# A change to a kernel

A Trainium2 kernel in raw Bass. Each change is traced through the code before it is run; then its result is given, and at the end why.

## The inputs

From the reference program:

~~~python
D_MODEL = 1024
BATCH = 1
SEQ = 256
DEPTH = 2
HEAD_DIM = 64
A_HEADS = 4
IDX_HEADS = 8
IDX_DIM = 64
DSA_TOPK_MAX = 256
DSA_IDX_SCALE = (IDX_HEADS ** -0.5) * (IDX_DIM ** -0.5)
B_HEADS = 4
MOBA_BLOCK = 256
MOBA_TOPK = 3
MOBA_Q_CHUNK = 64
C_HEADS = 8
Q_BLOCK = 128
D_FF = 2816
ROPE_THETA = 10000.0
RMS_EPS = 1e-6
A_WIDTH = A_HEADS * HEAD_DIM
B_WIDTH = B_HEADS * HEAD_DIM
C_WIDTH = C_HEADS * HEAD_DIM
MIX_WIDTH = A_WIDTH + B_WIDTH + C_WIDTH
IN_SIZES = (A_WIDTH, HEAD_DIM, HEAD_DIM, IDX_HEADS * IDX_DIM, IDX_DIM, IDX_HEADS,
            B_WIDTH, B_WIDTH, B_WIDTH,
            C_WIDTH, C_WIDTH, C_WIDTH, C_HEADS, C_WIDTH)
IN_WIDTH = sum(IN_SIZES)
POOL_WIDTH = 512
POOL_WINDOWS = (2, 4, 8, 16)
POOL_GROUPS = len(POOL_WINDOWS)
POOL_GROUP_DIM = POOL_WIDTH // POOL_GROUPS
GLA_HEADS = 4
GLA_DK = 64
GLA_DV = 128
GLA_KEY_WIDTH = GLA_HEADS * GLA_DK
GLA_VAL_WIDTH = GLA_HEADS * GLA_DV
GLA_GATE_RANK = 16
GLA_GATE_TAU = 16.0
GLA_CHUNK = 64
MLA_HEADS = 8
def setup_inputs(seed=0):
    out = dict(first_inputs(seed))
    for name, value in second_inputs(seed + 1).items():
        if name != "x":
            out[name + "_2"] = value
    return out
def setup_inputs(seed=0):
    import zlib
    import numpy as np
    out = dict(_drawn_inputs(seed))
    spreads = {}
    factors = {'a_q_norm': 3.562,
     'a_k_norm': 3.149,
     'b_q_norm': 3.802,
     'b_k_norm': 4.117,
     'c_q_norm': 3.568,
     'c_k_norm': 3.326,
     'norm_post_mix_2': 2.733,
     'norm_post_ffn_2': 3.663,
     'pool_scale_2': 3.296,
     'gla_norm_2': 5.078,
     'mla_q_norm_2': 8.0,
     'mla_kv_norm_2': 8.0}
    for name, (base, spread) in spreads.items():
        noise = np.random.default_rng([zlib.crc32(name.encode()), seed]).standard_normal(out[name].shape)
        drawn = base * np.exp(spread * noise) if base else spread * noise
        out[name] = __import__('jax').numpy.asarray(drawn.astype(out[name].dtype))
    for name, factor in factors.items():
        out[name] = (out[name] * factor).astype(out[name].dtype)
    return out
~~~

## The kernel

This version passes the check below. Parts that the changes do not touch are left out, as marked.

~~~python
from contextlib import ExitStack
import math
import numpy as np
import concourse.bass as bass
from concourse import mybir
F32 = mybir.dt.float32
F32R = mybir.dt.float32r
BF16 = mybir.dt.bfloat16
I32 = mybir.dt.int32
U32 = mybir.dt.uint32
ALU = mybir.AluOpType
ACT = mybir.ActivationFunctionType
AX_X = mybir.AxisListType.X
P = 128
SEQ, D, DEPTH = 256, 1024, 2
TT = SEQ // P
KC = D // P
F = 2816
STEPS = F // 256
# ... lines 20 to 22 left out
STATS_FFN, STATS_MIX = 6, 0
PART = 2048
# ... lines 25 to 41 left out
WOUT1 = [(0, 512, 4, 4), (512, 512, 4, 4), (0, 1024, 0, 2), (0, 1024, 2, 2)]
# ... lines 43 to 61 left out
    for g, (name, c, n, kc) in enumerate(groups):
# ... lines 63 to 67 left out
WO2 = [(c, 512, k, 4) for k in (0, 4) for c in (0, 512)]
# ... lines 69 to 108 left out
FF = F // P
# ... lines 110 to 117 left out
    parts, stages = [], []
# ... lines 119 to 134 left out
PARTS, STAGES = program_parts()
NP_ = len(PARTS)
# ... lines 137 to 140 left out
H_BEFORE = [KC * r - 4 * sum(t == "mix2" for t, _, _ in STAGES[:r]) + 4 * sum(t == "ff2" for t, _, _ in STAGES[:r]) for r in range(len(STAGES))]
# ... lines 142 to 149 left out
def build(nc, w, out):
    with ExitStack() as ctx:
# ... lines 152 to 156 left out
        hid_hl = nc.alloc_sbuf_tensor_at("hid_hl", [P, FF, 2, SEQ], F32R, offset=arena_at)
        m_hl = nc.alloc_sbuf_tensor_at("m_hl", [P, KC, 2, SEQ], F32R, offset=arena_at + 4 * 13728)
# ... lines 159 to 164 left out
        x_hl = sb("x_hl", [P, KC, 2, SEQ], F32R)
# ... lines 166 to 178 left out
        ps = ctx.enter_context(nc.psum_tensor("ps", [P, 8, 512], F32))
# ... lines 180 to 184 left out
        ones_col = cst("ones")[:, 0:KC]
# ... lines 186 to 192 left out
        const_in, tables_in, gains_in, setup_done = sem("const_in"), sem("tables_in"), sem("gains_in"), sem("setup_done")
# ... lines 194 to 197 left out
        chunk_done, h_ready, xhi_ready, xlo_ready = sem("chunk_done"), sem("h_ready"), sem("xhi_ready"), sem("xlo_ready")
        sq_ready, acc_ready, sum_done, mean_ready = sem("sq_ready"), sem("acc_ready"), sem("sum_done"), sem("mean_ready")
        root_ready, bcast_done = sem("root_ready"), sem("bcast_done")
        gained_ready, sets_clear = sem("gained_ready"), sem("sets_clear")
        up_free, scaled_ready, silu_ready, hid_ready = sem("up_free"), sem("scaled_ready"), sem("silu_ready"), sem("hid_ready")
        hidhi_ready, hidlo_ready = sem("hidhi_ready"), sem("hidlo_ready")
        out_ready, out_done = sem("out_ready"), sem("out_done")
        pT_before = [0, 1, 3, 4, 6, 7, 9, 10, 12]
        S = {n: sem(n) for n in (
            "post_mean", "post_root", "turn_done", "thi_ready", "tlo_ready", "rows_ready", "gmean", "groot",
            "proj_ready", "normed", "rope_ready", "cqk_ready", "qkT_done", "qkT_ready",
            "idx_done", "relu_ready", "idx_used", "mask_ready", "absz_ready", "ln_ready", "logf_ready",
            "cum_done", "aug_ready", "scores_done", "max_ready", "exp_ready", "pT_done", "pT_ready", "o_done",
            "o_ready", "poolT_done", "poolT_ready", "a1T_done", "a1T_ready",
# ... lines 212 to 218 left out
        def view(buf, i):
            _, _, _, kc, _, n = PARTS[i]
# ... lines 221 to 228 left out
        def split_lo(dve, i):
            if i >= NP_:
                return
            dve.wait_ge(high_ready, i + 1)
            s, n = i % RING, n_of(i)
            nc.vector.tensor_tensor(w_lo[:, s, 0:n], raw[:, s, 0:n], w_hi[:, s, 0:n].bitcast(F32),
                                    ALU.subtract).then_inc(low_ready, 1)
# ... lines 236 to 251 left out
        def pair_banks(p):
            return 2 * (p % 3)
        def down_bank(c):
            return (6, 0, 4, 2)[c // 2] + c % 2
# ... lines 256 to 283 left out
        mixed = rows
# ... lines 285 to 301 left out
        eps_ms, rstd, post = stat[:, 2:4], stat[:, 4:6], stat[:, 6:8]
# ... lines 303 to 357 left out
        QK_UNITS = [((12, 13), ("cqk_ready", 1), 0), ((14, 15), ("cqk_ready", 1), 1), ((3, 4), ("rope_ready", 1), 2),
# ... lines 359 to 364 left out
        def _(sp):
            sp.dma_start(h[:, 0:4, :], w["x_t"][:, 0:4, :]).then_inc(x_in[0], 16)
            sp.dma_start(raw[:, 0, 0:1024], w["parts"][0, :, 0:1024]).then_inc(first_in, 16)
            sp.dma_start(h[:, 4:8, :], w["x_t"][:, 4:8, :]).then_inc(x_in[1], 16)
            sp.dma_start(raw[:, 0, 1024:2048], w["parts"][0, :, 1024:2048]).then_inc(raw_in[0], 16)
            for i in range(1, NP_):
                if i >= RING:
                    sp.wait_ge(low_ready, i - RING + 1)
                sp.dma_start(raw[:, i % RING, 0:n_of(i)], w["parts"][i, :, 0:n_of(i)]).then_inc(raw_in[i % RING], 16)
# ... lines 374 to 381 left out
        def matmul3(out_, a_hi, a_lo, b_hi, b_lo, start, stop):
            nc.tensor.matmul(out_, a_hi, b_hi, start=start, stop=False, skip_group_check=True)
            nc.tensor.matmul(out_, a_hi, b_lo, start=False, stop=False, skip_group_check=True)
            return nc.tensor.matmul(out_, a_lo, b_hi, start=False, stop=stop, skip_group_check=True)
# ... lines 386 to 391 stand in the diff
            def part_ready(i):
                pe.wait_ge(low_ready, i + 1)
            def stats_sum(bank):
                pe.wait_ge(acc_ready, due("acc_ready"))
                for t in range(TT):
                    m = nc.tensor.matmul(ps[:, bank, t:t + 1], acc[:, t * P:(t + 1) * P], ones_col[:, 0:1], start=True,
                                         stop=True, skip_group_check=True)
                m.then_inc(sum_done, 1)
            def to_rows(bank, col):
                for t in range(TT):
                    m = nc.tensor.matmul(ps[:, bank, SEQ + t * P:SEQ + (t + 1) * P], col[:, t:t + 1].to_broadcast([P, P]), ident,
                                         start=True, stop=True, skip_group_check=True)
                m.then_inc(bcast_done, 1)
            def ffn(i0, post_norm):
                x0 = due("xlo_ready", KC) - KC
                u0 = due("up_free", 2 * STEPS) - 2 * STEPS
                h0 = due("hidlo_ready", STEPS) - STEPS
                stats_at = 1 if i0 else 2
                for p in range(2 * STEPS):
# ... lines 411 to 417 left out
                    hi, lo = view(w_hi, i), view(w_lo, i)
# ... lines 419 to 428 stand in the diff
                            pe.wait_ge(xlo_ready, x0 + c + 1)
# ... lines 430 to 438 stand in the diff
                    for n, (k0, kc) in enumerate(((0, 8), (8, 8), (16, 6))):
                        i = i0 + 2 * STEPS + 3 * q + n
# ... lines 441 to 451 stand in the diff
                if post_norm:
                    stats_sum(STATS_FFN)
                    pe.wait_ge(root_ready, due("root_ready"))
                    to_rows(STATS_FFN, post)
            def turn(ready, n, src, o=0, bank=0):
                for t in range(TT):
                    pe.wait_ge(*ready[t])
                    for c in range(n):
                        m = nc.tensor.transpose(ps[:, bank + c // 2, (c % 2) * SEQ + t * P:(c % 2) * SEQ + (t + 1) * P],
                                                src[:, t, o + c * P:o + (c + 1) * P], ident)
                        if t == TT - 1 and (c % 2 == 1 or c == n - 1):
                            m.then_inc(S["turn_done"], 1)
            def whole_x(c):
                return x_hi(c), x_lo(c)
            def parts_of(buf):
                return lambda c: (buf[:, c, 0, :], buf[:, c, 1, :])
            def project(i, banks, chunks, o=0, opens=True, closes=True, free=None, ready=None, x=whole_x, between=None):
                part_ready(i)
                if free is not None:
                    pe.wait_ge(*free)
                n_all = PARTS[i][5]
                hi, lo = view(w_hi, i), view(w_lo, i)
                for t in range(TT):
                    if t == 1 and between is not None:
                        between()
                    for c0 in range(0, n_all, 512):
                        n = min(512, n_all - c0)
                        for c in range(chunks):
                            if t == 0 and c0 == 0 and ready is not None and ready(o + c) is not None:
                                pe.wait_ge(*ready(o + c))
# ... lines 482 to 487 left out
            def project_group(i0, parts, m, x0, between=None):
                (g, last), (_, _, c, kc) = groups_of(parts)[m], parts[m]
                free = (S["proj_ready"], g - 1) if g >= 2 and c == 0 else None
                ready = None
# ... lines 492 to 498 stand in the diff
                hi, lo = view(w_hi, i), view(w_lo, i)
# ... lines 500 to 513 stand in the diff
                        nc.tensor.matmul(mixer_out(c), hs[0], m_hi, start=m == 0 and k == 0, stop=False, skip_group_check=True)
                        nc.tensor.matmul(mixer_out(c), hs[0], m_lo, start=False, stop=False, skip_group_check=True)
                        mm = nc.tensor.matmul(mixer_out(c), hs[1], m_hi, start=False, stop=last and k == kc - 1, skip_group_check=True)
                    if last and n < n_all // P - 1:
                        mm.then_inc(chunk_done, 1)
                mm.then_inc(part_used, 1)
# ... lines 520 to 536 left out
            def batch_turn(batches, i):
                pe.wait_ge(S["exp_ready"], 4 * i + 4)
                if i:
                    pe.wait_ge(S["o_ready"], i)
# ... lines 541 to 555 left out
            def mixer1(s, i0):
# ... lines 557 to 561 left out
                def qk_turn(u):
                    blks, ready, bank = QK_UNITS[u]
# ... lines 564 to 582 left out
                def turn_p(i):
                    batch_turn(B1, i)
                def weigh(i):
                    batch_values(B1, i)
# ... lines 587 to 611 left out
                def after_part(m):
# ... lines 613 to 622 left out
                    if m == 8:
# ... lines 624 to 629 left out
                        nc.tensor.matmul(ps[:, 1, P:SEQ], log_f[:, 1, :], cst("upto"), start=False, stop=True,
                                         skip_group_check=True).then_inc(S["cum_done"], 1)
# ... lines 632 to 640 left out
                    if 10 <= m <= 13:
                        scores(m - 9)
                        pe.wait_ge(S["proj_ready"], 5)
                        weigh(m - 10)
                    if m == 14:
                        pe.wait_ge(S["proj_ready"], 7)
# ... lines 647 to 649 left out
                        weigh(4)
# ... lines 651 to 653 left out
                    project_group(i0, WIN1, m, x0, lambda: within_part(m))
                    after_part(m)
# ... lines 656 to 665 stand in the diff
                weigh(6)
# ... lines 667 to 676 stand in the diff
                x0 = due("xlo_ready", KC) - KC
                due("root_ready")
                def a1_turn():
                    pe.wait_ge(S["proj_ready"], 2)
# ... lines 681 to 710 left out
                def gla_att():
# ... lines 712 to 719 left out
                    pe.wait_ge(S["proj_ready"], 6)
# ... lines 721 to 752 left out
                def pool_diff():
                    pe.wait_ge(S["proj_ready"], 10)
                    pe.wait_ge(S["o_ready"], 4)
                    for g in range(4):
# ... lines 757 to 760 left out
                        m = nc.tensor.matmul(ps[:, 2 + g // 2, c + P:c + SEQ], u[:, 1, :], table[:, SEQ:SEQ + P], start=False, stop=True,
                                             skip_group_check=True)
# ... lines 763 to 830 left out
                for m, (name, _, _, k, kc, g, last) in enumerate(MIX2):
# ... lines 832 to 835 left out
                    if g == 0:
                        ready = lambda c: (xlo_ready, x0 + c + 1)
                    elif name == "w_mla_uq_2":
                        x, ready = parts_of(c_hl), lambda c: (S["tlo_ready"], 2)
                    elif name == "w_mla_ukv_2":
                        x, o, ready = parts_of(c_hl), 3, lambda c: (S["tlo_ready"], 3)
                    elif name == "w_a_2":
                        x, ready = parts_of(y_hl), lambda c: (S["tlo_ready"], 6 + c // 2)
                    elif name == "w_b_2":
                        x, o = parts_of(y_hl), 4
                    elif name == "w_c_2":
                        x, ready = whole_x, lambda c: (S["tlo_ready"], 8 + c // 2)
                    project(i0 + m, pair_bank(g), kc, o, k == 0, last, free, ready, x, lambda: within_part(m))
                    after_part(m)
                def merged_x(c):
                    return (x_hi(4 + c), x_lo(4 + c)) if c < 4 else (y_hl[:, c, 0, :], y_hl[:, c, 1, :])
# ... lines 852 to 858 stand in the diff
                stats_sum(STATS_MIX)
                pe.wait_ge(root_ready, due("root_ready"))
                to_rows(STATS_MIX, post)
            def warm_up(n):
                for _ in range(n):
                    nc.tensor.matmul(ps[:, 7, :], unsel[:, 0, 0:P], unsel[:, :, :].rearrange("p a b -> p (a b)"), start=True, stop=True,
                                     skip_group_check=True)
# ... lines 866 to 879 left out
        def _(act):
            due = Due()
            def next_x(s, c, wait=True):
                if wait:
                    act.wait_ge(h_ready, due("h_ready"))
                nc.scalar.activation(x_hi(c), h[:, c, :], ACT.Copy, scale=gains[:, s, c:c + 1]).then_inc(xhi_ready, 1)
            def square(src, c):
# ... lines 887 to 899 stand in the diff
                    return
                for c in range(KC):
                    next_x(s + 1, c, c % 2 == 0)
                for c in range(KC):
                    square(h[:, c, :], c)
            def ffn(s, i0, post_norm):
                due("root_ready")
                for p in range(2 * STEPS):
                    split_hi(act, i0 + p + 3)
                    if p % 2 == 0:
                        act.wait_ge(scaled_ready, due("scaled_ready"))
                        nc.scalar.activation(g_tmp, g_tmp, ACT.Silu).then_inc(silu_ready, 1)
                    else:
                        act.wait_ge(hid_ready, due("hid_ready"))
                        nc.scalar.copy(hid_hl[:, p - 1:p + 1, 0, :], u_tmp.rearrange("p (f n) -> p f n", f=2)).then_inc(hidhi_ready, 1)
# ... lines 915 to 918 left out
                for q in range(KC // 2):
                    split_hi(act, i0 + 2 * STEPS + 3 * q + 3)
                    split_hi(act, i0 + 2 * STEPS + 3 * q + 4)
                    for c in (2 * q, 2 * q + 1):
                        if post_norm:
                            act.wait_ge(h_ready, due("h_ready"))
# ... lines 925 to 955 left out
            def evacuate(i0, m):
                (g, last), (c0, n, _, _) = groups_of(WIN1)[m], WIN1[m]
                if not last:
                    return
                act.wait_ge(part_used, i0 + m + 1)
                if g == 0:
                    act.wait_ge(root_ready, due("root_ready"))
                for t in range(TT):
                    e = nc.scalar.activation(proj[:, t, c0:c0 + n], ps[:, 4 + 2 * (g % 2) + t, 0:n], ACT.Copy, scale=rstd[:, t:t + 1])
                e.then_inc(S["proj_ready"], 1)
            def mixer1(s, l, i0):
# ... lines 967 to 975 left out
                def qk_copy(u):
                    blks, _, bank = QK_UNITS[u]
                    n = len(blks) * SEQ
                    act.wait_ge(S["qkT_done"], u + 1)
                    dst = qkT[:, blks[0]:blks[0] + len(blks), :].rearrange("p a b -> p (a b)")
                    if blks[0] >= 12:
                        x = blks[0] // 16
                        e = nc.scalar.activation(dst, ps[:, bank, 0:n], ACT.Copy, scale=c_gain[:, x:x + 1])
                    else:
                        e = nc.scalar.copy(dst, ps[:, bank, 0:n])
                    e.then_inc(S["qkT_ready"], 1)
# ... lines 987 to 1005 left out
                def within_part(m):
# ... lines 1007 to 1018 left out
                    if m == 12:
                        qk_copy(8)
                def after_part(m):
                    last = groups_of(WIN1)[m][1]
                    if m < 9:
# ... lines 1024 to 1030 stand in the diff
                    if m == 5:
                        qk_copy(1)
                    if m == 6:
                        act.wait_ge(S["absz_ready"], 1)
                        nc.scalar.activation(z_ln, z_abs, ACT.Exp, scale=-1.0).then_inc(S["ln_ready"], 1)
                        act.wait_ge(S["ln_ready"], 1)
# ... lines 1037 to 1056 stand in the diff
                        act.wait_ge(S["idx_used"], 8)
                        act.wait_ge(S["proj_ready"], 6)
                        group_squares(B_Q, 512)
                    if m == 13:
                        act.wait_ge(S["proj_ready"], 7)
# ... lines 1062 to 1083 stand in the diff
                split_hi(act, i0 + 21)
            def mixer2(s, l, i0):
# ... lines 1086 to 1089 left out
                def evac(m, logits=ACT.Sigmoid):
                    name, c0, n, _, _, g, _ = MIX2[m]
                    act.wait_ge(part_used, i0 + m + 1)
                    if g == 0:
                        act.wait_ge(root_ready, due("root_ready"))
                    for a, b, func in ((0, G_R, ACT.Copy), (G_R, POOL_U, ACT.Silu), (POOL_U, GATES, ACT.Copy), (GATES, IN2, logits)):
                        a, b = max(a, c0), min(b, c0 + n)
                        if a >= b:
                            continue
                        for t in range(TT):
                            dst = gates[:, t, a - GATES:b - GATES] if a >= GATES else proj2[:, t, a:b]
                            e = nc.scalar.activation(dst, ps[:, 4 + 2 * (g % 2) + t, a - c0:b - c0], func, scale=rstd[:, t:t + 1])
                    e.then_inc(S["proj_ready"], 1)
                def evac_queries(m):
# ... lines 1104 to 1108 left out
                    e.then_inc(S["proj_ready"], 1)
                def evac_keys(m):
                    _, c0, _, _, _, g, _ = MIX2[m]
                    h0 = c0 // P
# ... lines 1113 to 1120 left out
                    e.then_inc(S["proj_ready"], 1)
                def row_squares(c0, n, seen, col):
                    act.wait_ge(S["proj_ready"], seen)
# ... lines 1124 to 1126 left out
                def copy_heads(u, bank):
                    act.wait_ge(S["qkT_done"], u + 1)
                    dst = mla_qT if u < 4 else mla_kT
                    x = 2 * (u % 4)
                    nc.scalar.copy(dst[0:96, x:x + 2, :].rearrange("p a b -> p (a b)"), ps[0:96, bank, :]).then_inc(S["headT_ready"], 1)
# ... lines 1132 to 1155 left out
                def after_part(m):
# ... lines 1157 to 1164 left out
                    if m == 10:
                        for x, dst in enumerate((q_decT, k_invT)):
                            act.wait_ge(S["gT_done"], x + 1)
# ... lines 1168 to 1173 stand in the diff
                    if m == 14:
                        copy_heads(6, 0)
# ... lines 1176 to 1190 left out
                    if m == 19:
                        logits = gates[:, :, 0:512]
                        act.wait_ge(S["proj_ready"], 11)
# ... lines 1194 to 1200 left out
                    if m == 23:
                        turned_hi(mdue, 4, pool_scale, y_hl)
                    if m == 26:
                        turned_hi(mdue, 4, ones_col, x_hl, bank=2)
                    if m == 30:
# ... lines 1206 to 1212 stand in the diff
                    after_part(m)
                i0 += len(MIX2)
                turned_hi(mdue, 4, ones_col, y_hl, o=4, bank=2)
# ... lines 1216 to 1230 left out
            for half in range(2):
# ... lines 1232 to 1235 left out
                nc.scalar.copy(w_hi[:, 0, 1024 * half:1024 * half + 1024],
# ... lines 1237 to 1245 stand in the diff
            nc.scalar.copy(later_bf[:, :], cst("later")).then_inc(setup_done, 1)
# ... lines 1247 to 1258 left out
        def _(dve):
            due = Due()
# ... lines 1261 to 1265 left out
            def inverse_root(mdue, dst, sums_, n):
                nc.vector.tensor_scalar(dst, sums_, 1 / n, EPS, ALU.mult, ALU.add).then_inc(S["gmean"], 1)
                dve.wait_ge(S["groot"], mdue("groot"))
            def next_x_lo(s, c):
                dve.wait_ge(xhi_ready, due("xhi_ready"))
                nc.vector.scalar_tensor_tensor(x_lo(c), h[:, c, :], gains[:, s, c:c + 1], x_hi(c).bitcast(F32), ALU.mult,
                                               ALU.subtract).then_inc(xlo_ready, 1)
            def add_square(c):
                dve.wait_ge(sq_ready, due("sq_ready"))
                if c == 0:
                    return
                m = nc.vector.tensor_tensor(acc, squares[:, 0, :] if c == 1 else acc, squares[:, c, :], ALU.add)
                if c == KC - 1:
                    m.then_inc(acc_ready, 1)
                else:
                    step(m)
            def token_roots(bank):
                dve.wait_ge(sum_done, due("sum_done"))
                step(nc.vector.tensor_scalar(eps_ms, ps[:, bank, 0:TT], EPS / D, EPS * EPS, ALU.mult, ALU.add))
                nc.vector.tensor_scalar(rstd, ps[:, bank, 0:TT], 1 / D, EPS, ALU.mult, ALU.add).then_inc(mean_ready, 1)
            def row_factor(bank):
                dve.wait_ge(bcast_done, due("bcast_done"))
# ... lines 1288 to 1293 stand in the diff
                    nc.vector.scalar_tensor_tensor(post, ps[:, bank, 0:TT], 1 / D, eps_ms, ALU.mult, ALU.add).then_inc(mean_ready, 1)
# ... lines 1295 to 1301 stand in the diff
                    pair = gained[:, 2 * q:2 * q + 2, :]
                    for _ in range(2):
                        dve.wait_ge(gained_ready, due("gained_ready"))
                    step(nc.vector.tensor_tensor(pair, pair, row_b.unsqueeze(1).to_broadcast([P, 2, SEQ]), ALU.mult))
                    nc.vector.tensor_tensor(h[:, 2 * q:2 * q + 2, :], h[:, 2 * q:2 * q + 2, :], pair,
                                            ALU.add).then_inc(out_ready if last else h_ready, 1)
# ... lines 1308 to 1310 left out
                if not last:
                    next_x_lo(s + 1, KC - 2)
# ... lines 1313 to 1325 stand in the diff
                    dve.wait_ge(part_used, i0 + p + 1)
                    b = pair_banks(p)
# ... lines 1328 to 1330 left out
                    elif taken:
                        dve.wait_ge(hidlo_ready, taken)
# ... lines 1333 to 1338 left out
                def hidden(j):
                    dve.wait_ge(up_free, 2 * STEPS * FFN_BEFORE[s] + 2 * j + 2)
                    dve.wait_ge(silu_ready, due("silu_ready"))
                    nc.vector.tensor_tensor(u_tmp, g_tmp, u_tmp, ALU.mult).then_inc(hid_ready, 1)
                def hidden_lo(j):
                    dve.wait_ge(hidhi_ready, due("hidhi_ready"))
                    nc.vector.tensor_tensor(hid_hl[:, 2 * j:2 * j + 2, 1, :], u_tmp.rearrange("p (f n) -> p f n", f=2),
# ... lines 1346 to 1355 stand in the diff
                    split_lo(dve, i0 + 3)
                    both(u_tmp, 1)
                row_factor(STATS_FFN)
                scaled_gate(0)
                split_lo(dve, i0 + 4)
                hidden(0)
                for j in range(1, STEPS):
# ... lines 1363 to 1365 left out
                    split_lo(dve, i0 + 2 * j + 3)
                    both(u_tmp, 2 * j + 1)
                    hidden(j)
                    split_lo(dve, i0 + 2 * j + 4)
                    if s == 0 and j == 1:
                        rope2_angles()
# ... lines 1372 to 1378 stand in the diff
                        t = gained[:, c, :]
                        wait_chunk(dve, s, c)
                        m = nc.vector.tensor_reduce(t, ps[:, b, :].rearrange("p (x n) -> p n x", x=2), AX_X, ALU.add)
                        if post_norm_:
                            m.then_inc(h_ready, 1)
# ... lines 1384 to 1388 left out
                        nc.vector.tensor_tensor(h[:, c, :], h[:, c, :], t, ALU.add).then_inc(h_ready, 1)
# ... lines 1390 to 1415 left out
            def batch_values(batches, i):
# ... lines 1417 to 1420 left out
                nc.vector.tensor_tensor(b["out"].rearrange("p (a b) -> p a b", a=4), ps[:, 2, 0:256].rearrange("p (a b) -> p a b", a=4),
                                        r_inv.unsqueeze(2).to_broadcast([P, 4, 64]), ALU.mult).then_inc(S["o_ready"], 1)
            def mixer1(s, l, i0):
# ... lines 1424 to 1441 left out
                def gain_heads(x, first, n, g):
                    for t in range(TT):
                        src = x[:, t, 64 * first:64 * (first + n)].rearrange("p (h n) -> p h n", n=64)
# ... lines 1445 to 1461 left out
                def top_rounds(n):
                    for _ in range(n):
                        qt, r = rounds.pop(0)
                        nk = (qt + 1) * P
                        src = score[:, qt, 0:nk] if r == 0 else work[:, qt, 0:nk]
                        step(nc.vector.max(top8, src))
                        step(nc.vector.match_replace(work[:, qt, 0:nk], top8, src, NEG))
                        if r == TOPK // 8 - 1:
                            nc.vector.tensor_tensor(unsel[:, qt, 0:nk], work[:, qt, 0:nk], score[:, qt, 0:nk],
                                                    ALU.is_equal).then_inc(S["mask_ready"], 1)
# ... lines 1472 to 1477 left out
                def within_part(m):
# ... lines 1479 to 1483 left out
                        add_index(5)
# ... lines 1485 to 1490 stand in the diff
                    if m == 14:
                        for t in range(TT):
                            dve.wait_ge(S["gate_ready"], t + 1)
# ... lines 1494 to 1500 stand in the diff
                    if m == 5:
# ... lines 1502 to 1545 left out
                split_lo(dve, i0 + 18)
                turned_p(6)
                turned_lo(mdue, 2, ones_col, m_hl, bank=3)
                maxima(7)
                weighed(6)
# ... lines 1551 to 1558 stand in the diff
                    nc.vector.tensor_tensor(h[:, c, :], h[:, c, :], mixer_out(c), ALU.add).then_inc(h_ready, 1)
# ... lines 1560 to 1565 stand in the diff
                dve.wait_ge(tables_in, 16)
                dve.wait_ge(small2_in, 16 * (l + 1))
                dve.wait_ge(sets_clear, MIXERS_BEFORE[s])
                token_roots(STATS_MIX)
                due("root_ready")
# ... lines 1571 to 1583 left out
                def decayed():
                    dve.wait_ge(S["proj_ready"], 3)
# ... lines 1586 to 1607 left out
                def gla_rows():
                    dve.wait_ge(S["go_done"], 2)
                    for par in range(2):
                        if par:
                            dve.wait_ge(S["gosq_ready"], 1)
                        for t in range(TT):
                            dst = gla_o[:, t, :].rearrange("p (c q n) -> p c q n", c=2, q=2)[:, :, par, :]
# ... lines 1615 to 1630 left out
                def branch(n):
# ... lines 1632 to 1635 left out
                    dst = merged[:, :, 512 * m:512 * (m + 1)]
# ... lines 1637 to 1640 left out
                        nc.vector.tensor_tensor(dst, gate, y, ALU.mult).then_inc(S["branch_used"], 1)
# ... lines 1642 to 1644 left out
                        nc.vector.tensor_tensor(dst, dst, gate, ALU.add).then_inc(S["branch_used"], 1)
# ... lines 1646 to 1722 left out
            for half in range(2):
                dve.wait_ge(x_in[half], 16)
                for c in range(4 * half, 4 * half + 4):
                    next_x_lo(0, c)
                dve.wait_ge((first_hi, high_ready)[half], 1)
# ... lines 1728 to 1734 stand in the diff
                if tag == "mix":
                    mixer1(s, l, i0)
                elif tag == "mix2":
# ... lines 1738 to 1741 left out
        def _(pool):
            due = Due()
# ... lines 1744 to 1758 left out
            def token_roots(v):
                pool.wait_ge(mean_ready, due("mean_ready"))
                nc.gpsimd.tensor_tensor(v, v, cst("minus_half").to_broadcast([P, v.shape[1]]), ALU.pow).then_inc(root_ready, 1)
# ... lines 1762 to 1769 left out
            pool.wait_ge(const_in, 16)
            for s, (tag, l, i0) in enumerate(STAGES):
                token_roots(rstd)
                if s and STAGES[s - 1][0] in ("mix", "mix2"):
                    pool.wait_ge(hidlo_ready, STEPS * FFN_BEFORE[s] + 3)
# ... lines 1775 to 1826 left out
def lay_out(inputs):
# ... lines 1828 to 1832 left out
    parts = np.zeros((NP_, P, PART), np.float32)
    for i, (name, l, r0, kc, c0, n) in enumerate(PARTS):
# ... lines 1835 to 1866 left out
~~~

## The check

Each version is built for the chip and then run in the instruction-level simulator with its race detector on. The run must end, and the outputs must be finite and agree with the reference within bounds. A version can fail by a data race, a semaphore race, a deadlock, NaN or inf, wrong values, a read of memory that it has not written, or a refusal by the build. The simulator fills memory that was never written with NaN and refuses most reads of bytes that still belong to an earlier tile.

## Change 1, to the kernel above

~~~diff
--- before.py
+++ after.py
@@ -386,6 +386,12 @@
         def matmul_pair(bank, w_h, w_l, hl, start, stop):
             nc.tensor.matmul(ps[:, bank, :], w_h, hl.rearrange("p x n -> p (x n)"), start=start, stop=False, skip_group_check=True)
             return nc.tensor.matmul(ps[:, bank, 0:SEQ], w_l, hl[:, 0, :], start=False, stop=stop, skip_group_check=True)
+        def matmul_run(bank, kc, w_h, w_l, hl, start, stop):
+            for c in range(kc):
+                nc.tensor.matmul(ps[:, bank, :], w_h(c), hl(c).rearrange("p x n -> p (x n)"), start=start and c == 0, stop=False, skip_group_check=True)
+            for c in range(kc):
+                m = nc.tensor.matmul(ps[:, bank, 0:SEQ], w_l(c), hl(c)[:, 0, :], start=False, stop=stop and c == kc - 1, skip_group_check=True)
+            return m
         @block.tensor
         def _(pe):
             due = Due()
@@ -419,10 +425,18 @@
                     order = [(c, f) for f in range(2) for c in range(KC)]
                     if p == 0:
                         order = [(c, f) for c in range(KC) for f in range(2)]
+                    if p:
+                        order = []
+                        for f in range(2):
+                            if p == stats_at and f == 1:
+                                pe.wait_ge(const_in, 16)
+                                stats_sum(STATS_FFN)
+                            if p == stats_at + 1 and f == 1:
+                                pe.wait_ge(root_ready, due("root_ready"))
+                                to_rows(STATS_FFN, rstd)
+                            m = matmul_run(pair_banks(p) + f, KC, lambda c: hi[:, c, f * P:(f + 1) * P], lambda c: lo[:, c, f * P:(f + 1) * P],
+                                           lambda c: x_hl[:, c, :, :], True, True)
                     for c, f in order:
-                        if p == stats_at and (c, f) == (0, 1):
-                            pe.wait_ge(const_in, 16)
-                            stats_sum(STATS_FFN)
                         if i == 0 and (c, f) == (KC // 2, 0):
                             part_ready(0)
                         if p == 0 and f == 0:
@@ -430,9 +444,6 @@
                         m = matmul_pair(pair_banks(p) + f, hi[:, c, f * P:(f + 1) * P], lo[:, c, f * P:(f + 1) * P],
                                         x_hl[:, c, :, :], c == 0, c == KC - 1)
                     m.then_inc(part_used, 1)
-                    if p == stats_at:
-                        pe.wait_ge(root_ready, due("root_ready"))
-                        to_rows(STATS_FFN, rstd)
                 for q in range(KC // 2):
                     if q == 1:
                         pe.wait_ge(up_free, u0 + 2 * STEPS)
@@ -441,11 +452,10 @@
                         part_ready(i)
                         hi, lo = view(w_hi, i), view(w_lo, i)
                         for c in range(2):
-                            for k in range(kc):
-                                if q == 0 and c == 0 and (k0 + k) % 2 == 0:
-                                    pe.wait_ge(hidlo_ready, h0 + (k0 + k) // 2 + 1)
-                                m = matmul_pair(down_bank(2 * q + c), hi[:, k, c * P:(c + 1) * P], lo[:, k, c * P:(c + 1) * P],
-                                                hid_hl[:, k0 + k, :, :], k0 + k == 0, k0 + k == FF - 1)
+                            if q == 0 and c == 0:
+                                pe.wait_ge(hidlo_ready, h0 + (k0 + kc) // 2)
+                            m = matmul_run(down_bank(2 * q + c), kc, lambda k: hi[:, k, c * P:(c + 1) * P], lambda k: lo[:, k, c * P:(c + 1) * P],
+                                           lambda k: hid_hl[:, k0 + k, :, :], k0 == 0, n == 2)
                             if n == 2 and c == 0:
                                 m.then_inc(chunk_done, 1)
                         m.then_inc(part_used, 1)
@@ -492,7 +502,7 @@
                 if g == 0:
                     ready = lambda k: (xlo_ready, x0 + k + 1)
                 project(i0 + m, pair_bank(g), kc, c, c == 0, last, free, ready, between=(lambda: stats_sum(STATS_MIX)) if m == 1 else between)
-            def project_out(i0, parts, m, ready=None, read=None, held={}, between=None, x=parts_of(m_hl)):
+            def project_out(i0, parts, m, ready=None, read=None, held={}, stops={}, x=parts_of(m_hl), singly=False):
                 i = i0 + m
                 c0, n_all, k0, kc = parts[m]
                 part_ready(i)
@@ -500,14 +510,16 @@
                 last = m == 3 or parts is WO2 and m == 2
                 for n in range(n_all // P):
                     c = c0 // P + n
-                    if between is not None and n == n_all // 256:
-                        between()
+                    if n in stops:
+                        stops[n]()
                     if n in held:
                         pe.wait_ge(*held[n])
                     if last and c >= 4:
                         pe.wait_ge(read[0], read[1] + c - 3)
                     for k in range(kc):
-                        if n == 0 and ready is not None and k % 2 == 0:
+                        if n == 0 and singly:
+                            pe.wait_ge(S["tlo_ready"], ready + k + 1)
+                        elif n == 0 and ready is not None and k % 2 == 0:
                             pe.wait_ge(S["tlo_ready"], ready + k // 2 + 1)
                         hs = (hi[:, k, n * P:(n + 1) * P], lo[:, k, n * P:(n + 1) * P])
                         m_hi, m_lo = x(k0 + k)
@@ -656,10 +668,10 @@
                 def turn_a1():
                     pe.wait_ge(S["qkT_ready"], 11)
                     turn_p(5)
-                project_out(i0 + 15, WOUT1, 0, 0, held={0: (S["tlo_ready"], 2), 2: (S["proj_ready"], 8)}, between=turn_a1)
+                project_out(i0 + 15, WOUT1, 0, 0, held={0: (S["tlo_ready"], 2), 2: (S["proj_ready"], 8)}, stops={2: turn_a1})
                 scores(6)
                 weigh(5)
-                project_out(i0 + 15, WOUT1, 1, between=lambda: turn_p(6))
+                project_out(i0 + 15, WOUT1, 1, stops={2: lambda: turn_p(6)})
                 turn([(S["o_ready"], 6)] * 2, 2, mixed, bank=3)
                 scores(7)
                 pe.wait_ge(S["proj_ready"], 8)
@@ -667,10 +679,10 @@
                 def turn_b1():
                     pe.wait_ge(S["tlo_ready"], 3)
                     turn_p(7)
-                project_out(i0 + 15, WOUT1, 2, 2, between=turn_b1)
-                weigh(7)
-                turn([(S["o_ready"], 8)] * 2, 2, mixed, o=2 * P, bank=3)
-                project_out(i0 + 15, WOUT1, 3, 3, read=(h_ready, H_BEFORE[s]))
+                def turn_b_rows():
+                    turn([(S["o_ready"], 8)] * 2, 2, mixed, o=2 * P, bank=3)
+                project_out(i0 + 15, WOUT1, 2, 2, stops={4: turn_b1, 5: lambda: weigh(7), 7: turn_b_rows})
+                project_out(i0 + 15, WOUT1, 3, 3, read=(h_ready, H_BEFORE[s]), singly=True)
             def mixer2(s, l, i0):
                 pe.wait_ge(tables_in, 16)
                 pe.wait_ge(sets_clear, MIXERS_BEFORE[s])
@@ -852,7 +864,7 @@
                 def turn_second():
                     turn([(S["branch_used"], 6)] * 2, 4, merged, o=4 * P, bank=2)
                 k = i0 + len(MIX2)
-                project_out(k, WO2, 0, 9, held={0: (S["branch_used"], 5), 2: (S["branch_used"], 6)}, between=turn_second, x=merged_x)
+                project_out(k, WO2, 0, 9, held={0: (S["branch_used"], 5), 2: (S["branch_used"], 6)}, stops={2: turn_second}, x=merged_x)
                 project_out(k, WO2, 1, x=merged_x)
                 project_out(k, WO2, 2, 11, x=merged_x)
                 project_out(k, WO2, 3, read=(gained_ready, KC * POSTS_BEFORE[s]), x=merged_x)
@@ -887,13 +899,13 @@
                 nc.scalar.activation(squares[:, c, :], src, ACT.Square).then_inc(sq_ready, 1)
             def post_gain(s, c, src):
                 nc.scalar.activation(gained[:, c, :], src, ACT.Copy, scale=gains[:, POST_GAIN[s], c:c + 1]).then_inc(gained_ready, 1)
-            def turned_hi(mdue, n, gain, dst, o=0, bank=0):
+            def turned_hi(mdue, n, gain, dst, o=0, bank=0, singly=False):
                 for c in range(n):
                     if c % 2 == 0:
                         act.wait_ge(S["turn_done"], mdue("turn_done"))
                     m = nc.scalar.activation(dst[:, o + c, 0, :], ps[:, bank + c // 2, (c % 2) * SEQ:(c % 2 + 1) * SEQ], ACT.Copy,
                                              scale=gain[:, c:c + 1])
-                    if c % 2 == 1 or c == n - 1:
+                    if singly or c % 2 == 1 or c == n - 1:
                         m.then_inc(S["thi_ready"], 1)
             def after_post(s):
                 if s + 1 == len(STAGES):
@@ -1024,7 +1036,11 @@
                         evacuate(i0, m)
                     if m in (1, 5, 7):
                         act.wait_ge(S["proj_ready"], groups_of(WIN1)[m][0] + 1)
+                        if m == 7:
+                            qk_copy(4)
                         group_squares(*{1: (C_Q, 512), 5: (A_Q, 320), 7: (C_K, 512)}[m])
+                    if m == 9:
+                        qk_copy(6)
                     split_hi(act, i0 + m + 3)
                     if m == 4:
                         qk_copy(0)
@@ -1037,20 +1053,20 @@
                         nc.scalar.activation(z_abs, z_ln, ACT.Ln, bias=1.0).then_inc(S["ln_ready"], 1)
                         qk_copy(2)
                         qk_copy(3)
-                    if m == 7:
-                        qk_copy(4)
                     if m == 8:
                         relu(2)
                         relu(3)
                         forget_terms()
                     if m == 9:
-                        qk_copy(6)
                         relu(6)
                         relu(7)
                     if m in (9, 11, 13):
                         evacuate(i0, m)
                     if m == 14:
                         turned_hi(mdue, 4, ones_col, m_hl, o=4, bank=4)
+                        qk_copy(9)
+                        evacuate(i0, m)
+                        qk_copy(10)
                     if m >= 9:
                         weights(m - 9)
                     if m == 11:
@@ -1062,22 +1078,18 @@
                         for t in range(TT):
                             gate = proj[:, t, C_G:C_G + 512]
                             nc.scalar.activation(gate, gate, ACT.Sigmoid).then_inc(S["gate_ready"], 1)
-                    if m == 14:
-                        qk_copy(9)
-                        evacuate(i0, m)
-                        qk_copy(10)
                 for m in range(len(WIN1)):
                     within_part(m)
                     after_part(m)
                 turned_p(5)
                 split_hi(act, i0 + 18)
                 weights(6)
+                turned_hi(mdue, 2, ones_col, m_hl, bank=3)
                 split_hi(act, i0 + 19)
-                turned_hi(mdue, 2, ones_col, m_hl, bank=3)
                 weights(7)
                 turned_p(7)
+                turned_hi(mdue, 2, ones_col, m_hl, o=2, bank=3, singly=True)
                 split_hi(act, i0 + 20)
-                turned_hi(mdue, 2, ones_col, m_hl, o=2, bank=3)
                 for c in range(KC):
                     next_x(s + 1, c)
                     square(h[:, c, :], c)
@@ -1168,6 +1180,8 @@
                             nc.scalar.copy(dst.rearrange("p a b -> p (a b)"), ps[:, x, :]).then_inc(S["gT_ready"], 1)
                     if m in (10, 11):
                         evac_keys(m)
+                    if m == 9:
+                        evac(m)
                     if m == 13:
                         copy_heads(2, 0)
                         copy_heads(3, 1)
@@ -1206,7 +1220,7 @@
                         turned_hi(mdue, 4, ones_col, x_hl, o=4)
                     if m == 16:
                         evac(m, ACT.Copy)
-                    elif m in (5, 9, 13, 14, 18, 20, 22, 24, 26):
+                    elif m in (5, 13, 14, 18, 20, 22, 24, 26):
                         evac(m)
                 for m in range(len(MIX2)):
                     within_part(m)
@@ -1237,9 +1251,13 @@
                                raw[:, 0, 1024 * half:1024 * half + 1024]).then_inc((first_hi, high_ready)[half], 1)
                 if half == 0:
                     act.dma_start(const[:, 0:SETUP_W], w["const"][:, 0:SETUP_W]).then_inc(const_in, 16)
+            for c in range(3):
+                square(h[:, c, :], c)
             split_hi(act, 1)
+            for c in range(3, 5):
+                square(h[:, c, :], c)
             split_hi(act, 2)
-            for c in range(KC):
+            for c in range(5, KC):
                 square(h[:, c, :], c)
             act.wait_ge(const_in, 16)
             nc.scalar.activation(neg_ident[:, :], ident, ACT.Copy, scale=NEG).then_inc(setup_done, 1)
@@ -1288,6 +1306,8 @@
                 step(nc.vector.tensor_copy(row_b, ps[:, bank, SEQ:2 * SEQ]))
             def post_norm(s, bank, scaled, part, added=0):
                 for c in range(added, KC):
+                    if c == 5:
+                        split_lo(dve, part)
                     add_square(c)
                 dve.wait_ge(sum_done, due("sum_done"))
                 if scaled:
@@ -1295,7 +1315,6 @@
                 else:
                     nc.vector.tensor_scalar(post, ps[:, bank, 0:TT], 1 / D, EPS, ALU.mult, ALU.add).then_inc(mean_ready, 1)
                 due("root_ready")
-                split_lo(dve, part)
                 row_factor(bank)
                 last = s + 1 == len(STAGES)
                 for q in range(KC // 2):
@@ -1313,13 +1332,13 @@
                     next_x_lo(s + 1, KC - 1)
                     for c in range(KC):
                         add_square(c)
-            def turned_lo(mdue, n, gain, dst, o=0, bank=0):
+            def turned_lo(mdue, n, gain, dst, o=0, bank=0, singly=False):
                 for c in range(n):
-                    if c % 2 == 0:
+                    if singly or c % 2 == 0:
                         dve.wait_ge(S["thi_ready"], mdue("thi_ready"))
                     m = nc.vector.scalar_tensor_tensor(dst[:, o + c, 1, :], ps[:, bank + c // 2, (c % 2) * SEQ:(c % 2 + 1) * SEQ],
                                                        gain[:, c:c + 1], dst[:, o + c, 0, :].bitcast(F32), ALU.mult, ALU.subtract)
-                    if c % 2 == 1 or c == n - 1:
+                    if singly or c % 2 == 1 or c == n - 1:
                         m.then_inc(S["tlo_ready"], 1)
             def ffn(s, i0, post_norm_):
                 def both(dst, p):
@@ -1346,10 +1365,10 @@
                                             hid_hl[:, 2 * j:2 * j + 2, 0, :].bitcast(F32), ALU.subtract).then_inc(hidlo_ready, 1)
                 both(g_tmp, 0)
                 if s == 0:
+                    for c in range(5, KC):
+                        add_square(c)
                     split_lo(dve, i0 + 3)
                     both(u_tmp, 1)
-                    for c in range(KC):
-                        add_square(c)
                 token_roots(STATS_FFN)
                 due("root_ready")
                 if s:
@@ -1372,7 +1391,7 @@
                 hidden_lo(STEPS - 1)
                 for q in range(KC // 2):
                     split_lo(dve, i0 + 2 * STEPS + 3 * q + 3)
-                    if q < KC // 2 - 1:
+                    if q < KC // 2 - 1 or post_norm_:
                         split_lo(dve, i0 + 2 * STEPS + 3 * q + 4)
                     for c in (2 * q, 2 * q + 1):
                         b = down_bank(c)
@@ -1485,6 +1504,7 @@
                     if m >= 10:
                         turned_p(m - 10)
                     if m == 12:
+                        top_rounds(2)
                         step(scale_heads(proj[:, :, B_Q:C_G], 8))
                         gain_heads(proj[:, :, B_Q:C_G], 0, 4, 2)
                         gain_heads(proj[:, :, B_Q:C_G], 4, 4, 3)
@@ -1494,7 +1514,7 @@
                             dve.wait_ge(S["o_ready"], 4)
                             c = mixed[:, t, 512:1024]
                             nc.vector.tensor_tensor(c, c, proj[:, t, C_G:C_G + 512], ALU.mult).then_inc(S["gated"], 1)
-                    top_rounds({10: 4, 11: 4, 12: 1, 13: 3}.get(m, 0))
+                    top_rounds({10: 4, 11: 4, 13: 2}.get(m, 0))
                 def after_part(m):
                     if m in (1, 7):
                         head_means(8)
@@ -1551,8 +1571,7 @@
                 split_lo(dve, i0 + 19)
                 turned_p(7)
                 weighed(7)
-                turned_lo(mdue, 2, ones_col, m_hl, o=2, bank=3)
-                split_lo(dve, i0 + 20)
+                turned_lo(mdue, 2, ones_col, m_hl, o=2, bank=3, singly=True)
                 due("sq_ready", KC)
                 for c in range(KC):
                     wait_chunk(dve, s, c)
@@ -1560,6 +1579,7 @@
                     if c:
                         next_x_lo(s + 1, c - 1)
                 next_x_lo(s + 1, KC - 1)
+                split_lo(dve, i0 + 20)
                 split_lo(dve, i0 + 21)
             def mixer2(s, l, i0):
                 mdue = Due()
@@ -1728,7 +1748,11 @@
                 a = slice(1024 * half, 1024 * half + 1024)
                 nc.vector.tensor_tensor(w_lo[:, 0, a], raw[:, 0, a], w_hi[:, 0, a].bitcast(F32),
                                         ALU.subtract).then_inc((first_lo, low_ready)[half], 1)
+            for c in range(3):
+                add_square(c)
             split_lo(dve, 1)
+            for c in range(3, 5):
+                add_square(c)
             split_lo(dve, 2)
             dve.wait_ge(const_in, 16)
             for s, (tag, l, i0) in enumerate(STAGES):
~~~

### Trace

1. Hunks in order.
- `matmul_run` is added: all hi matmuls over 512 columns, then all lo matmuls over columns 0:256 of one bank.
- ffn up loop: for p >= 1 it uses `matmul_run`; `stats_sum` stays before f=1 of `stats_at`, and `to_rows` moves to f=1 of `stats_at + 1` (bank 6).
- ffn down loop: one `hidlo_ready` wait per part of q=0.
- `project_out`: `stops` replaces `between`, and `singly` is added. In mixer1, `weigh(7)` and the last `turn` (bank 3) move inside WOUT1 part 2.
- ACT: `turned_hi` gets `singly`; `qk_copy` 4, 6, 9, 10, `evacuate(14)`, mixer1's two bank-3 `turned_hi` calls, mixer2's `evac(9)` and the start-up squares move.
- DVE: `split_lo` in `post_norm` moves to c == 5; `turned_lo` gets `singly`; start-up `add_square`s, `top_rounds` and `split_lo(i0 + 20)` move; ffn q=3 gets a further `split_lo` if `post_norm_`.

2. Does `matmul_run` keep the sums? With kc=8, the c=0 hi matmul starts the bank and covers 0:512. The other seven accumulate, then eight lo matmuls add to 0:256. The PSUM page's zero region is the whole bank, and only the first matmul has start. In the down loop, start is `k0 == 0` and stop is `n == 2`, so parts 0:8, 8:16, 16:22 form one group per bank. The lambdas run before c or f changes. Same terms, new order: it closes.

3. Can the later `to_rows` starve DVE? In stage 0, `stats_at` is 2, so `to_rows` falls in p=3, f=1. Part 3 needs `low_ready` 4. DVE issues `both(g_tmp, 0)`, `add_square(5..7)`, `split_lo(dve, i0 + 3)` and `both(u_tmp, 1)`, all before `row_factor`. ACT issues `split_hi(act, i0 + p + 3)` at p=0 before its `scaled_ready` wait. Banks 0 and 1 for p=3 were drained by `both(g_tmp, 0)`. In later stages `to_rows` is in p=2, banks 4 and 5; part i0+2 is the previous mixer's i0+21, still split at its end. The rows go to bank 6, which no pair bank (0 to 5) uses. No cycle is visible; the waits of lines 411 to 417 are left out.

4. Hidden waits: (0+8)//2=4, (8+8)//2=8, (16+6)//2=11, offset by h0. STEPS is 11, so the last wait equals the stage's last `hidlo_ready`. DVE reaches `hidden_lo(STEPS - 1)` before the down chunks. It closes.

5. Start-up squares: ACT emits `sq_ready` for c = 0..7 in order, around `split_hi` 1 and 2. DVE consumes 0..2, 3..4, then 5..7 in ffn. c=1 initialises `acc` from two squares, and c=7 raises `acc_ready` before PE needs it at p=2, f=1. All eight are taken once. It closes.

6. `post_norm`: is its part split twice, or not at all? At c == 5 it is split only if `added` <= 5. In ffn with `post_norm_`, q=3 now splits i0+22+9+4 = i0+35. If `added` is 6 or more, the c == 5 split is skipped and q=3 replaces it. If it is 5 or less, both may run. The call's `added` and `part` are in lines left out, so this place is undecided. A mix2 call with the default 0 hits c == 5 once.

7. Mixer order near the output projection. ACT: `split_hi(18)`, `weights(6)`, `turned_hi` bank 3, `split_hi(19)`, `weights(7)`, `turned_p(7)`, `turned_hi` singly, `split_hi(20)`. PE: WOUT1 part 1 with `turn_p(6)`, turn into bank 3, `scores(7)`, `weigh(6)`, then part 2 with `turn_p(7)` at n=4, `weigh(7)` at n=5, turn at n=7. `exp_ready` 32 needs `weights(7)`, which needs nothing of PE's part 2. The n=7 turn needs `o_ready` 8 from `weighed(7)`, after `weigh(7)`. `turn_p(7)` rewrites bank 3 only after the `tlo_ready` 3 wait at k=0 and in `turn_b1`, so the bank's older readers have finished by then. No cycle is visible.

8. Counts under `singly`. `tlo_ready` in mixer1: four chunks at o=4 give 2, the first pair gives 3, and the last pair now gives 4 and 5. PE waits `ready + k + 1` = 4 and 5. `thi_ready` is raised twice and `turned_lo` waits twice. Mixer2's absolute counts come after its `sets_clear` wait. The counts close.

9. What do those finer increments let overlap? PE's `turn(... o=2 * P, bank=3)` puts c=0 in bank 3 columns 0:256 and c=1 in bank 3 columns 256:512. ACT reads `ps[:, bank + c // 2, ...]`: c=0 then c=1, both bank 3, all 128 partitions. Before the change `thi_ready` rose only at c=1, so DVE touched the bank after ACT's last read of it. With n=4 calls, DVE works in one bank while ACT moves to the next.
Now ACT's c=0 raises `thi_ready`, and DVE passes its first wait and reads bank 3 columns 0:256. ACT's next instruction is c=1, reading bank 3 columns 256:512, with no wait because `c % 2 == 0` is false.

10. Could something else separate them? DVE's program before this is `split_lo(19)`, `turned_p(7)`, `weighed(7)`. PE's turn waits for `o_ready` 8, which is `weighed(7)` itself, so DVE has finished earlier work and is parked on `thi_ready`. ACT's c=1 is a 256-column activation, directly queued. Nothing orders DVE's c=0 against it, and the timing makes overlap nearly certain. The PSUM page states that ScalarE-read with VectorE-read on one bank and quadrant, disjoint columns included, raises `PSUM_COLLISION` and gives wrong data. This is an unordered bank conflict, although no bytes are shared. Whether the detector applies the rule to two reads is not printed; on the chip rule it is a fault.

11. Remaining places. `top_rounds`: 4+4+1+3 = 12 before, 4+4+2+2 = 12 now. `split_lo(20)` still precedes 21, and part 20 is first used in the next stage. `qk_copy(4)` now precedes `group_squares(C_K)` and `split_hi(i0 + 10)`; PE's turn for unit 4 is in omitted lines, as is the unit's full entry. `qk_copy(9)`, `evacuate(14)`, `qk_copy(10)` before `weights(5)`: `turn_p(5)` is needed only in WOUT1 part 0, after part 14. Mixer2's `evac(9)` moves above `split_hi(act, i0 + m + 3)` and above branches for other m.

12. Ranking: the bank-3 overlap of ACT's c=1 read with DVE's c=0 read in the `singly` pair is the one fault the printed lines show. The `added` question stays open. The forecast is a PSUM bank conflict, with the doubt resting on whether read against read is reported.

Verdict before the run: it fails with a data race (chance of passing: 45 in 100).

### Result

The version failed with a data race.

~~~text
PsumBankConflict: PSUM bank conflict (core 0): DVE READ(ps) and the earlier Activation READ(ps) both use PSUM bank 3, partitions 0-31, and nothing orders them: the earlier instruction is Activation instruction #220 and engine DVE is only synchronized with Activation instructions through #219.
Prior Instruction I-12568 : ACT Activation out=[dt.float32r@m_hl_50_set+1536:[[4096, 128], [1, 256]]] in=[dt.float32@ps_set+1792:[[4096, 128], [1, 256]], 0, dt.float32@const_set+402:[[2725, 128], [1, 1]], 0] func=ActivationFunctionType.Copy  update:S[thi_ready]++1
Current Instruction I-15059 : DVE TensorScalarPtr wait:S[thi_ready]>=4 out=[dt.float32r@m_hl_50_set+1280:[[4096, 128], [1, 256]]] in=[dt.float32@ps_set+1536:[[4096, 128], [1, 256]], dt.float32@const_set+401:[[2725, 128], [1, 1]], dt.float32@m_hl_50_set+1024:[[4096, 128], [1, 256]]] op0=AluOpType.mult reverse0=False op1=AluOpType.subtract reverse1=False apply_transpose=False is_tensor_scalar_addr=False is_scalar_tensor_tensor=True is_tensor_tensor_scan=False negate_second_output=False  update:S[tlo_ready]++1
~~~

## Trying a fix

Steps 9 and 10 found it: Activation #220 reads ps_set+1792 while DVE, released by thi_ready>=4 and synchronized only through #219, reads ps_set+1536, both bank 3. The repair must hold DVE until both ACT reads finish; `tlo_ready` can still rise per chunk, keeping PE's finer start.

~~~diff
--- before.py
+++ after.py
@@ -900,5 +900,5 @@
             def post_gain(s, c, src):
                 nc.scalar.activation(gained[:, c, :], src, ACT.Copy, scale=gains[:, POST_GAIN[s], c:c + 1]).then_inc(gained_ready, 1)
-            def turned_hi(mdue, n, gain, dst, o=0, bank=0, singly=False):
+            def turned_hi(mdue, n, gain, dst, o=0, bank=0):
                 for c in range(n):
                     if c % 2 == 0:
@@ -906,5 +906,5 @@
                     m = nc.scalar.activation(dst[:, o + c, 0, :], ps[:, bank + c // 2, (c % 2) * SEQ:(c % 2 + 1) * SEQ], ACT.Copy,
                                              scale=gain[:, c:c + 1])
-                    if singly or c % 2 == 1 or c == n - 1:
+                    if c % 2 == 1 or c == n - 1:
                         m.then_inc(S["thi_ready"], 1)
             def after_post(s):
@@ -1089,5 +1089,5 @@
                 weights(7)
                 turned_p(7)
-                turned_hi(mdue, 2, ones_col, m_hl, o=2, bank=3, singly=True)
+                turned_hi(mdue, 2, ones_col, m_hl, o=2, bank=3)
                 split_hi(act, i0 + 20)
                 for c in range(KC):
@@ -1335,5 +1335,5 @@
             def turned_lo(mdue, n, gain, dst, o=0, bank=0, singly=False):
                 for c in range(n):
-                    if singly or c % 2 == 0:
+                    if c % 2 == 0:
                         dve.wait_ge(S["thi_ready"], mdue("thi_ready"))
                     m = nc.vector.scalar_tensor_tensor(dst[:, o + c, 1, :], ps[:, bank + c // 2, (c % 2) * SEQ:(c % 2 + 1) * SEQ],
~~~

`thi_ready` reaches 4 only after ACT's second bank-3 read, and DVE waits once for that count, so the two engines no longer overlap there. `tlo_ready` still gives 4 and 5 for PE's two waits. The signal and wait counts balance. The remaining risk is a later fault that the stop hid, chiefly the undecided `added` of step 6 or mixer2's moved `evac(9)`; a pass is the likelier outcome. Chance of passing: 83 in 100.

The patched version passed the check.

The run confirms that raising `thi_ready` once per pair closes the conflict, and no other fault showed; the patched version was not run on a chip. The patch cures the fault. Holding DVE back is one repair and not, as the try says, the only one: the two chunks in different banks would meet the rule as well. The patch gives up DVE's start on the first chunk beside ACT's second read, while `tlo_ready` per chunk and the rest of the change stay. No run tested the other hunks alone, so none is proven by itself.

## Why change 1 failed

The deciding rule is on the Trainium skill's PSUM page: two engines may not access one bank and quadrant at the same time, even to read disjoint columns. Before the change, `thi_ready` rose only after c=1, ACT's last read of the bank, so DVE's wait covered both reads. By that page a chip would be harmed if the reads overlap, which is likely: `PSUM_COLLISION` and mostly wrong data. This was not run on a chip.

The trace in hindsight. Steps 9 and 10 decided it. The result settles step 10's doubt whether read against read is reported; it is. The patched version keeps the `split_lo` hunks of step 6, so its open question caused no failure in the simulator; the arguments of that call are not printed. Steps 3, 6 and 11 partly rested on left-out lines. Step 3 says of all later stages that part i0+2 is the previous mixer's i0+21; that fits a stage after `mixer1` only, because the printed `if m == 30` shows that `MIX2` goes past part 21. The counts of step 8 hold for the failing version, but balanced counts do not show that two engines stay apart in a bank.

To carry over. When a semaphore raised once per pair of chunks is split to one per chunk, check whether both chunks share a PSUM bank and quadrant: the consumer engine may then read or write there beside the producer's next access, and disjoint columns do not help.
